# A change to a kernel

A Trainium2 kernel in raw Bass. Each change is traced through the code before it is run; then its result is given, and at the end why.

## The inputs

From the reference program:

~~~python
D_MODEL = 1024
BATCH = 1
SEQ = 512
DEPTH = 2
GRID_W = 64
CTX_LEN = 256
HEAD_DIM = 64
ROPE_THETA = 10000.0
Q_BLOCK = 128
RMS_EPS = 1e-6
H_A = 8
NOPE_A = 64
ROPE_A = 32
V_A = 64
Q_LORA = 384
KV_LORA = 256
H_B = 8
KV_B = 2
G_B = H_B // KV_B
AB_IN = Q_LORA + KV_LORA + ROPE_A + H_B * HEAD_DIM + 2 * KV_B * HEAD_DIM
AB_OUT = H_A * V_A + H_B * HEAD_DIM
H_C = 16
WIN_R = 8
WIN_C = 16
C_WIDTH = H_C * HEAD_DIM
N_GROUPS = 4
EXPERTS_PER_GROUP = 8
N_EXPERTS = N_GROUPS * EXPERTS_PER_GROUP
TOP_K = 2
D_EXPERT = 512
MOE_BLOCK = 128
N_EVEN = (DEPTH + 1) // 2
N_ODD = DEPTH // 2
RET_HEADS = 4
RET_HEAD_DIM = 128
RET_CHUNK = 128
DSA_HEADS = 8
DSA_HEAD_DIM = 64
DSA_PATTERNS = ((128, 1), (512, 4), (2048, 16))
DSA_BLOCK = 128
T5_BUCKETS = 32
T5_MAX_DIST = 2048
MLSTM_HEADS = 4
MLSTM_HEAD_DIM = 256
MLSTM_CHUNK = 128
MLSTM_CONV = 4
D_FF = 2816
FFN_CONV = 3
LN_EPS = 1e-5
DEEPNORM_ALPHA = (2.0 * DEPTH) ** 0.25
DEEPNORM_BETA = (8.0 * DEPTH) ** -0.25
N_ODD_2 = DEPTH // 2
def setup_inputs(seed=0):
    out = dict(first_inputs(seed))
    for name, value in second_inputs(seed + 1).items():
        if name != "x":
            out[name + "_2"] = value
    return out
def setup_inputs(seed=0):
    import zlib
    import numpy as np
    out = dict(_drawn_inputs(seed))
    spreads = {}
    factors = {'norm_mix': 2.919,
     'mla_q_norm': 5.634,
     'mla_kv_norm': 3.095,
     'gqa_q_norm': 6.619,
     'gqa_k_norm': 6.248,
     'na_rpb': 8.0,
     'moe_b_rg': 8.0,
     'moe_b_re': 4.073,
     'rel_bias_2': 6.45,
     'odd_conv_w_2': 5.348,
     'ffn_conv_b_2': 8.0}
    for name, (base, spread) in spreads.items():
        noise = np.random.default_rng([zlib.crc32(name.encode()), seed]).standard_normal(out[name].shape)
        drawn = base * np.exp(spread * noise) if base else spread * noise
        out[name] = __import__('jax').numpy.asarray(drawn.astype(out[name].dtype))
    for name, factor in factors.items():
        out[name] = (out[name] * factor).astype(out[name].dtype)
    return out
~~~

## The kernel

This version passes the check below. Parts that the changes do not touch are left out, as marked.

~~~python
import math
from contextlib import ExitStack
import numpy as np
import concourse.bass as bass
from concourse import mybir
F32 = mybir.dt.float32
I32 = mybir.dt.int32
ACT = mybir.ActivationFunctionType
ALU = mybir.AluOpType
AX = mybir.AxisListType
PART = 128
BANK = 512
D = 1024
DC = D // PART
CTX, SEQ = 256, 512
TOK = CTX + SEQ
CTX_T, SEQ_T, TOK_T = CTX // PART, SEQ // PART, TOK // PART
LAT = slice(CTX, TOK)
DEPTH = 2
GRID_W = 64
ROWS = SEQ // GRID_W
H_A, NOPE_A, ROPE_A, V_A, Q_LORA, KV_LORA = 8, 64, 32, 64, 384, 256
QK_A = NOPE_A + ROPE_A
H_B, KV_B, HEAD = 8, 2, 64
AB_IN = Q_LORA + KV_LORA + ROPE_A + H_B * HEAD + 2 * KV_B * HEAD
H_C, WIN_R, WIN_C = 16, 8, 16
REL_R, REL_C = 2 * WIN_R - 1, 2 * WIN_C - 1
N_GROUPS, PER_GROUP, N_EXPERTS, D_EXPERT = 4, 8, 32, 512
# ... lines 29 to 31 left out
DSA_H = 8
# ... lines 33 to 40 left out
PARAM_BLOCKS = (
# ... lines 42 to 49 left out
    at = {}
    for b, entries in enumerate(PARAM_BLOCKS):
        r = 0
        for name, rows in entries:
# ... lines 54 to 62 left out
    return np.repeat(ang.T, 2, axis=0).astype(np.float32)
# ... lines 64 to 115 left out
class NormJob:
    def __init__(self, n, src, dst, gain, bias):
        self.n, self.src, self.dst, self.gain, self.bias = n, src, dst, gain, bias
class Load:
    def __init__(self, slot, source, ring, after):
        self.slot, self.source, self.ring, self.after = slot, source, ring, after
class Product:
    def __init__(self, operands, shape, take, load):
        self.operands, self.shape, self.take, self.load = operands, shape, take, load
class QueryGroup:
    def __init__(self, tiles, first):
        self.tiles, self.first = tiles, first
class Link:
    def __init__(self, eng, sem):
        self.eng, self.sem, self.n = eng, sem, 0
# ... lines 131 to 134 left out
def scope(nc, ctx, tag):
# ... lines 136 to 141 left out
    def sb(name, shape, dt=F32):
        return ctx.enter_context(nc.sbuf_tensor(f"{tag}_{name}", shape, dt))
    def ps(name, shape):
        return ctx.enter_context(nc.psum_tensor(f"{tag}_{name}", shape, F32))
    def sem(name):
        sems.append(nc.alloc_semaphore(f"{tag}_{name}"))
        return sems[-1]
    return sb, ps, sem
def load_stage(nc, A, K, P):
    with ExitStack() as ctx:
        sb, ps, sem = scope(nc, ctx, "load")
        tokens = sb("tokens", [PART, TOK_T, D])
        rows = sb("rows", [PART, len(PARAM_BLOCKS), PART])
# ... lines 155 to 183 left out
        def take(n):
            if n < TOK_T * 2:
                t, half = n // 2, n % 2
                return P.x[:, half * 4:half * 4 + 4, t * PART:(t + 1) * PART], turned[n % 4][:]
            b = n - TOK_T * 2
            return P.cols[:, b * PART:b * PART + used[b]], turned[n % 4][:, 0, 0:used[b]]
# ... lines 190 to 239 left out
def conditioning_stage(nc, A, P):
# ... lines 241 to 243 left out
    with ExitStack() as ctx:
        sb, ps, sem = scope(nc, ctx, "ada")
        slab = [sb(f"slab{s}", [PART, DC, BANK]) for s in range(SLOTS_IN)]
        rows = sb("rows", [2, DEPTH, 6 * D])
# ... lines 248 to 287 left out
        def _(dve):
# ... lines 289 to 301 left out
            nc.vector.tensor_scalar(P.gq_gain[:], P.cols[:, at:at + 1], HEAD ** -0.5, None, ALU.mult).then_inc(scaled, 1)
def norm_stage(nc, P, tag, jobs, eps, inv_n, sums=None, center=False):
    sums = P.ones if sums is None else sums
    C = max(len(j.src) for j in jobs)
    with ExitStack() as ctx:
        sb, ps, sem = scope(nc, ctx, tag)
# ... lines 308 to 317 left out
        def _(act):
            for n, j in enumerate(jobs):
                if n >= n_sq:
                    act.wait_ge(summed, n - n_sq + 1)
                for c, src in enumerate(j.src):
                    if center:
                        act.wait_ge(centered, first[n] + c + 1)
                    nc.scalar.activation(squares[n % n_sq][:, c, 0:j.n], j.dst[c] if center else src, ACT.Square).then_inc(squared, 1)
# ... lines 326 to 328 left out
                nc.scalar.activation(root[n % 2][:, 0:j.n], total[n % 2][:, 0:j.n], ACT.Sqrt, scale=inv_n,
                                     bias=P.eps[:, eps:eps + 1]).then_inc(rooted, 1)
                if j.bias is not None:
                    for c, dst in enumerate(j.dst):
                        act.wait_ge(scaled, first[n] + c + 1)
                        nc.scalar.activation(dst, dst, ACT.Identity, bias=j.bias[c]).then_inc(shifted, 1)
# ... lines 335 to 351 left out
        def _(dve):
            for n, j in enumerate(jobs):
                if center:
                    dve.wait_ge(mean_ready, n + 1)
                    for c, src in enumerate(j.src):
                        nc.vector.scalar_tensor_tensor(j.dst[c], mean[n % 2][:, 0:j.n], -inv_n, src, ALU.mult, ALU.add).then_inc(centered, 1)
# ... lines 358 to 365 left out
def modulate_jobs(P, l, which, spans):
    return [NormJob(
        n=t.stop - t.start,
        src=[P.x[:, c, t] for c in range(DC)],
        dst=[P.h[:, c, t] for c in range(DC)],
        gain=[P.scale[:, l, which, c, w:w + 1] for c in range(DC)],
        bias=[P.mod[:, l, 3 * which * DC + c, w:w + 1] for c in range(DC)],
    ) for t, w in spans]
def product_stage(nc, P, tag, loads, products, engines=("act", "dve"), banks=8):
    with ExitStack() as ctx:
        sb, ps, sem = scope(nc, ctx, tag)
        bank = [ps(f"bank{b}", [PART, BANK]) for b in range(banks)]
        rings = sorted({ld.ring for ld in loads})
        loaded = {r: sem(f"loaded{r}") for r in rings}
# ... lines 380 to 383 left out
        arrivals = []
# ... lines 385 to 387 left out
        def _(sp):
            for ld in loads:
                if ld.after is not None:
                    sp.wait_ge(ready, ld.after + 1)
                sp.dma_start(ld.slot, ld.source).then_inc(loaded[ld.ring], 16)
        def result(n):
            p = products[n]
            p0, rows, cols = p.shape
            return bank[n % banks][p0:p0 + rows, 0:cols]
        @block.tensor
        def _(pe):
            have = -1
            for n, p in enumerate(products):
                while have < p.load:
                    have += 1
                    pe.wait_ge(loaded[loads[have].ring], arrivals[have])
                if n >= banks:
                    m = n - banks
                    pe.wait_ge(taken[engines[m % E]], m // E + 1)
                for k, (lhs_t, rhs) in enumerate(p.operands):
                    last = nc.tensor.matmul(result(n), lhs_t, rhs, start=k == 0, stop=k == len(p.operands) - 1)
                last.then_inc(ready, 1)
        if "act" in engines:
            @block.scalar
            def _(act):
                for n in range(engines.index("act"), len(products), E):
                    act.wait_ge(ready, n + 1)
                    products[n].take("act", result(n)).then_inc(taken["act"], 1)
        if "dve" in engines:
            @block.vector
            def _(dve):
                for n in range(engines.index("dve"), len(products), E):
                    dve.wait_ge(ready, n + 1)
                    products[n].take("dve", result(n)).then_inc(taken["dve"], 1)
def copy_to(nc, dst, scale=None):
    def take(engine, result):
        if engine == "act":
            return nc.scalar.activation(dst, result, ACT.Copy, scale=1.0 if scale is None else scale)
        if scale is None:
            return nc.vector.tensor_copy(dst, result)
        return nc.vector.tensor_scalar(dst, result, scale, None, ALU.mult)
    return take
def add_scaled(nc, x, gate):
    def take(engine, result):
        return nc.vector.scalar_tensor_tensor(x, result, gate, x, ALU.mult, ALU.add)
    return take
def add_deep(nc, x):
    def take(engine, result):
        return nc.vector.scalar_tensor_tensor(x, x, ALPHA, result, ALU.mult, ALU.add)
    return take
def load(slot, source, ring=0, after=None):
    return Load(slot, source, ring, after)
def product(operands, shape, take, load=0):
    return Product(operands, shape, take, load)
def wide(t):
    return [slice(0, CTX), slice(CTX, TOK)] if t == TOK else [LAT]
def rows_of(w):
    return w.rearrange("(c p) n -> p c n", p=PART)
def rope_stage(nc, P, tag, K, items, spread=None):
    with ExitStack() as ctx:
        sb, ps, sem = scope(nc, ctx, tag)
# ... lines 449 to 481 left out
        if spread:
            @block.scalar
            def _(act):
                act.wait_ge(rotated, len(items))
# ... lines 486 to 494 stand in the diff
            with eng.Fori(0, run.pairs - 1) as i:
                body(run, i, run, i + 1)
        body(run, run.pairs - 1, runs[r + 1] if r + 1 < len(runs) else None, 0)
def attention_stage(nc, P, tag, runs, groups, n_keys):
    steps = [(g, t) for g, grp in enumerate(groups) for t in range(len(grp.tiles))]
    NT, G = len(steps), len(groups)
# ... lines 501 to 507 stand in the diff
    if biased:
        per_tile = [len(runs[0].bias(0, u // NT, steps[u % NT][1])) for u in range(U)]
# ... lines 510 to 517 stand in the diff
        probs_t = [[sb(f"probs_t{s}{g}", [PART, KC if len(grp.tiles) > 2 else CTX_T, len(grp.tiles) * PART])
                    for g, grp in enumerate(groups)] for s in range(2)]
        top = sb("top", [PART, 2])
        mass = sb("mass", [PART, 2])
        share = sb("share", [PART, 2])
        scores = [ps(f"scores{n}", [PART, 2 * BANK]) for n in range(2)]
        turned = ps("turned", [PART, 2 * BANK])
        mixed = [ps(f"mixed{n}", [PART, BANK]) for n in range(2)]
        staged = [sem(f"staged{s}") for s in range(2)]
# ... lines 527 to 530 left out
        block = ctx.enter_context(nc.Block())
        def ahead(run, i, after, j, u):
            if u + 2 < U:
                return run, i, u + 2
            return None if after is None else (after, j, u + 2 - U)
# ... lines 536 to 545 stand in the diff
                    stage_head(run, i, s)
            for r, run in enumerate(runs):
                if r == 0:
                    for s in range(2):
                        stage_head(run, 0, s)
# ... lines 551 to 556 left out
        def _(pe):
            pe.sem_inc(turned_ready, 2)
            def score(run, i, u):
                s, n = u // NT, u % NT
                g, t = steps[n]
# ... lines 562 to 573 stand in the diff
                def turn(u):
                    g, t = steps[u % NT]
                    keys = groups[g].tiles[t][1]
                    pe.wait_ge(probs_ready, n_turn * U + u + 3)
                    pe.wait_ge(turned_taken, n_turn * U + u + 1)
                    for c in range(keys // PART):
# ... lines 580 to 582 left out
                def mix(m, u):
# ... lines 584 to 586 left out
                    pe.wait_ge(turned_taken, n_turn * U + u + 2)
                    pe.wait_ge(mixed_taken, n_turn * V + m + 1)
# ... lines 589 to 596 left out
                for u in range(U):
# ... lines 598 to 600 left out
                    turn(u)
                    if waiting is not None:
                        mix(m, waiting)
                        m, waiting = m + 1, None
                    g, t = steps[u % NT]
# ... lines 606 to 611 stand in the diff
        @block.scalar
        def _(act):
            act.sem_inc(turned_taken, 1)
            act.sem_inc(mixed_taken, 2)
            if not biased:
                act.sem_inc(scores_free, 2)
            def exponent(run, i, u):
                g, t = steps[u % NT]
                keys = groups[g].tiles[t][1]
# ... lines 621 to 628 left out
                if not biased:
                    act.wait_ge(exp_ready, n_tile + 1)
                    act.sem_inc(scores_free, 1)
            def body(run, i, after, j):
                n_turn = i + run.before
                def copy_turned(u):
                    s, n = u // NT, u % NT
                    g, t = steps[n]
                    keys = groups[g].tiles[t][1]
                    act.wait_ge(turned_ready, n_turn * U + u + 3)
                    nc.scalar.activation(probs_t[s][g][:, 0:keys // PART, t * PART:(t + 1) * PART],
                                         turned[:, 0:keys].rearrange("p (c q) -> p c q", q=PART), ACT.Copy).then_inc(turned_taken, 1)
                def take(m):
                    s, g = m // G, m % G
                    act.wait_ge(mixed_ready, n_turn * V + m + 1)
                    n = len(groups[g].tiles) * PART
                    nc.scalar.activation(run.out(i, s, groups[g].tiles[0][0], n), mixed[m % 2][s * HEAD:(s + 1) * HEAD, 0:n],
                                         ACT.Copy).then_inc(mixed_taken, 1)
                waiting = False
                m = 0
                for u in range(U):
# ... lines 650 to 657 left out
                    waiting = t == len(groups[g].tiles) - 1
# ... lines 659 to 663 left out
        def _(dve):
            if biased:
                dve.sem_inc(scores_free, 2)
            dve.sem_inc(probs_ready, 2)
            def find_top(run, i, u):
                s, n = u // NT, u % NT
                g, t = steps[n]
                keys = groups[g].tiles[t][1]
                n_turn = i + run.before
                dve.wait_ge(scores_ready, n_turn * U + u + 1)
                src = scores[u % 2]
                if biased:
                    dve.wait_ge(probs_ready, n_turn * U + u + 1)
                    src = raised[u % 2]
                    for at, w, table in run.bias(i, s, t):
                        dst, raw = src[:, at:at + w], scores[u % 2][:, at:at + w]
                        if table is None:
                            nc.vector.tensor_copy(dst, raw).then_inc(biased_ready, 1)
# ... lines 682 to 685 left out
                        else:
                            nc.vector.tensor_tensor(dst, raw, table, ALU.add).then_inc(biased_ready, 1)
                    dve.wait_ge(biased_ready, n_turn * bias_steps[U - 1] + bias_steps[u])
                    dve.sem_inc(scores_free, 1)
                nc.vector.tensor_reduce(top[:, u % 2:u % 2 + 1], src[:, 0:keys], AX.X, ALU.max, negate=True).then_inc(top_ready, 1)
            def body(run, i, after, j):
                n_turn = i + run.before
                def normalise(u):
                    g, t = steps[u % NT]
                    keys = groups[g].tiles[t][1]
                    dve.wait_ge(exp_ready, n_turn * U + u + 1)
                    nc.vector.reciprocal(share[:, u % 2:u % 2 + 1], mass[:, u % 2:u % 2 + 1]).then_inc(share_ready, 1)
                    dve.wait_ge(share_ready, n_turn * U + u + 1)
                    dve.wait_ge(turned_ready, n_turn * U + u + 1)
                    nc.vector.tensor_scalar(probs[u % 2][:, 0:keys], raised[u % 2][:, 0:keys], share[:, u % 2:u % 2 + 1], None,
                                            ALU.mult).then_inc(probs_ready, 1)
                for u in range(U):
                    normalise(u)
# ... lines 704 to 709 stand in the diff
def latent_mixer(nc, A, K, P):
    with ExitStack() as ctx:
        sb, _, _ = scope(nc, ctx, "l0")
        qa = sb("qa", [QK_A, H_A, TOK])
# ... lines 714 to 720 stand in the diff
            sb, _, _ = scope(nc, low, "low")
            QC, KVC = Q_LORA // PART, KV_LORA // PART
            cq, ckv = sb("cq", [PART, QC, TOK]), sb("ckv", [PART, KVC, TOK])
            kr = sb("kr", [QK_A, TOK])
            with ExitStack() as wide_in:
                sb, _, _ = scope(nc, wide_in, "ab_in")
                GROUPS = ((0, 640), (640, AB_IN))
# ... lines 728 to 751 stand in the diff
                                            (0, PART, KV_B * HEAD), copy_to(nc, gv[:, t, :]), 1))
                product_stage(nc, P, "ab_in", loads, products)
            def norm_jobs(x, chunks, gain):
                return [NormJob(n=t.stop - t.start, src=[x[:, c, t] for c in cs], dst=[x[:, c, t] for c in cs],
                                        gain=[gain(c) for c in cs], bias=None) for t in spans for cs in chunks]
            def col(name):
                return lambda c: P.cols[:, P.col[name] + c:P.col[name] + c + 1]
# ... lines 759 to 765 stand in the diff
                wq = sb("wq", [PART, QC, H_A * QK_A])
                wkv = sb("wkv", [PART, KVC, H_A * (NOPE_A + V_A)])
                loads = [load(wq[:], rows_of(A["mla_w_q_up"][0]), 0), load(wkv[:], rows_of(A["mla_w_kv_up"][0]), 1)]
                products = []
                for h in range(H_A):
                    for t in spans:
# ... lines 772 to 774 left out
                for h in range(H_A):
                    at = h * (NOPE_A + V_A)
                    for t in spans:
                        n = t.stop - t.start
                        products.append(product([(wkv[:, c, at:at + NOPE_A], ckv[:, c, t]) for c in range(KVC)],
                                                (0, NOPE_A, n), copy_to(nc, ka[0:NOPE_A, h, t]), 1))
                wv = wkv[:].rearrange("p c (h e) -> p c h e", h=H_A)
                for t in range(TOK_T):
                    products.append(product([(ckv[:, c, t * PART:(t + 1) * PART], wv[:, c, :, NOPE_A:]) for c in range(KVC)],
                                            (0, PART, H_A * V_A), copy_to(nc, va[:, t, :]), 1))
                product_stage(nc, P, "ab_up", loads, products)
# ... lines 786 to 792 stand in the diff
            return QueryGroup(tiles=[(q0 + t * PART, keys) for t in range(tiles)], first=lambda c: 0)
        groups = [group(0, CTX_T, CTX), group(CTX, SEQ_T, TOK)]
# ... lines 795 to 825 stand in the diff
BLOCKS_MAX = N_EXPERTS + extra_blocks(TOK)
def expert_stage(nc, A, K, P, l, first_tok):
    n_tok = TOK - first_tok
    NT = n_tok // PART
    EXTRA = extra_blocks(n_tok)
# ... lines 831 to 833 left out
    with ExitStack() as ctx:
        sb, _, sem = scope(nc, ctx, tag)
# ... lines 836 to 848 left out
        def route():
            with ExitStack() as ctx:
# ... lines 851 to 884 left out
                def _(sp):
                    sp.dma_start(w_route[:, :, 0:N_GROUPS], rows_of(A["moe_w_rg"][l])).then_inc(consts_in, 16)
                    sp.dma_start(w_route[:, :, N_GROUPS:], rows_of(A["moe_w_re"][l])).then_inc(consts_in, 16)
# ... lines 888 to 891 left out
                    for s in range(2):
                        expert_weights(sp, s, bass.ds(s, 1))
                        sp.dma_start(w_down[s][:], rows_of(A["moe_w_down"][l, s])).then_inc(down_in[s], 16)
# ... lines 895 to 941 left out
                def _(dve):
# ... lines 943 to 962 left out
                    groups, experts = logits[:, :, 0:N_GROUPS], logits[:, :, N_GROUPS:]
# ... lines 964 to 1015 left out
        def blocks_run():
            with ExitStack() as ctx:
# ... lines 1018 to 1024 left out
                HALF = DC // 2
# ... lines 1026 to 1257 left out
def clear_stage(nc, P):
    with ExitStack() as ctx:
        sb, _, sem = scope(nc, ctx, "clear")
        zero = sb("zero", [SLOTS, D])
        zeroed, cleared = sem("zeroed"), sem("cleared")
# ... lines 1263 to 1272 left out
def streamed(nc, w, slots, first_product):
    loads = []
# ... lines 1275 to 1281 left out
def feature_slab(nc, products, slab, x, dst, spans, load_index, scale=None):
# ... lines 1283 to 1288 left out
        at = first_tok + t * PART
        products.append(product([(x[:, c, at:at + PART], slab[:, c, :]) for c in range(DC)], (0, PART, BANK),
                                copy_to(nc, dst(t)), load_index))
def window_tables(nc, A, K, P, tag, rpb_cols, heads, table):
    H = heads.stop - heads.start
    J = REL_R - 1
    PER = 4
    with ExitStack() as ctx:
        sb, ps, sem = scope(nc, ctx, tag)
# ... lines 1298 to 1308 left out
        def _(pe):
            pe.wait_ge(consts_in, 32)
            for n in range(GRID_W // PER):
                if n >= 2:
                    pe.wait_ge(taken, n - 1)
                for c in range(PER):
                    at = GRID_W - 1 - (n * PER + c)
                    for odd in range(2):
                        rows = slice(odd * GRID_W, (odd + 1) * GRID_W)
# ... lines 1318 to 1321 left out
        def _(dve):
            dve.wait_ge(consts_in, 32)
            for n in range(GRID_W // PER):
                dve.wait_ge(picked_ready, n + 1)
                cols = slice(n * PER, (n + 1) * PER)
                nc.vector.tensor_tensor(table[:, cols].rearrange("p c h j -> p c (h j)"), view(n).rearrange("p c h j -> p c (h j)"),
                                        outside[:, cols].unsqueeze(2).to_broadcast([PART, PER, H * J]), ALU.add).then_inc(taken, 1)
def neighbourhood_mixer(nc, A, K, P):
    with ExitStack() as ctx:
        sb, _, _ = scope(nc, ctx, "na")
# ... lines 1332 to 1335 left out
        with ExitStack() as low:
            sb, _, _ = scope(nc, low, "na_in")
            slots = [sb(f"slab{n}", [PART, DC, BANK]) for n in range(3)]
            loads, used = streamed(nc, A["na_w_in"][0], slots, 0)
# ... lines 1340 to 1371 left out
        P.o = P.h
        groups = [QueryGroup(tiles=[(t * PART, TOK) for t in range(SEQ_T)], first=lambda c: 0)]
        HALF = H_C // 2
        for part in range(2):
            with ExitStack() as low:
                sb, _, _ = scope(nc, low, f"win{part}")
                table = sb("table", [PART, GRID_W, HALF, REL_R - 1])
# ... lines 1379 to 1394 stand in the diff
def final_norm(nc, P):
    at = P.col["norm_final"]
    norm_stage(nc, P, "final", lat_norm_job(P, lambda c: P.cols[:, at + c:at + c + 1], None), 0, 1.0 / D)
def layer_norm(nc, P, l, which):
    g, b = (P.col[n] + (2 * l + which) * DC for n in ("ln_g_2", "ln_b_2"))
    norm_stage(nc, P, f"ln{l}{which}", lat_norm_job(P, lambda c: P.cols[:, g + c:g + c + 1], lambda c: P.cols[:, b + c:b + c + 1]),
               1, 1.0 / D, center=True)
def retention_stage(nc, K, P, q, k, v, y):
    with ExitStack() as ctx:
        sb, ps, sem = scope(nc, ctx, "ret")
        decay = sb("decay", [PART, RET_H, SEQ])
        weighted = [sb(f"weighted{n}", [PART, SEQ]) for n in range(2)]
        scores = [ps(f"scores{n}", [PART, BANK]) for n in range(2)]
# ... lines 1408 to 1449 left out
def gate_stage(nc, P, tag, y, gate, func, dst):
    n_chunks = y.shape[1]
    with ExitStack() as ctx:
        _, _, sem = scope(nc, ctx, tag)
# ... lines 1454 to 1460 left out
        def _(dve):
            for c in range(n_chunks):
                dve.wait_ge(opened, c + 1)
                nc.vector.tensor_tensor(dst(c), y[:, c, :], gate[:, c, :], ALU.mult).then_inc(done, 1)
def distance_tables(nc, A, K, P, table):
    SPAN = SEQ + PART
    with ExitStack() as ctx:
        sb, ps, sem = scope(nc, ctx, "dist")
        by_bucket, seen = sb("by_bucket", [T5_BUCKETS, SPAN]), sb("seen", [PART, SEQ])
        bias, bias_wide = sb("bias", [T5_BUCKETS, DSA_H]), sb("bias_wide", [T5_BUCKETS, DSA_H, PART])
        rows = [sb(f"rows{n}", [PART, SPAN]) for n in range(2)]
# ... lines 1472 to 1474 left out
        back = sem("back")
# ... lines 1476 to 1478 left out
        def _(sp):
            sp.dma_start(bias[:], A["rel_bias_2"]).then_inc(ins, 16)
            sp.dma_start(by_bucket[:], K["by_bucket"]).then_inc(ins, 16)
            sp.dma_start(seen[:], K["seen"]).then_inc(ins, 16)
            for h in range(DSA_H):
                sp.wait_ge(rows_ready, h + 1)
                sp.dma_start(P.t_dram[h].rearrange("(p y) -> p y", p=PART), rows[h % 2][:]).then_inc(out[h % 2], 16)
# ... lines 1486 to 1500 left out
        def _(dve):
            dve.wait_ge(ins, 48)
            nc.vector.tensor_copy(bias_wide[:], bias[:].unsqueeze(2).to_broadcast([T5_BUCKETS, DSA_H, PART])).then_inc(widened, 1)
            for h in range(DSA_H):
# ... lines 1505 to 1507 left out
                nc.vector.tensor_copy(rows[h % 2][:], acc[h % 2][:].rearrange("p b n -> p (b n)")[:, 0:SPAN]).then_inc(rows_ready, 1)
            dve.wait_ge(back, 16 * DSA_H)
            nc.vector.tensor_tensor(table[:], table[:], seen[:].unsqueeze(1).to_broadcast([PART, DSA_H, SEQ]), ALU.add).then_inc(added, 1)
def even_mixer(nc, A, K, P):
    with ExitStack() as ctx:
        sb, _, _ = scope(nc, ctx, "even")
# ... lines 1514 to 1516 left out
        qkd = sb("qkd", [PART, DSA_H, SEQ])
        vd = sb("vd", [PART, SEQ_T, DSA_H * HEAD])
        lat = [(LAT, slice(0, SEQ))]
        with ExitStack() as low:
            sb, _, _ = scope(nc, low, "even_in")
            slots = [sb(f"slab{n}", [PART, DC, BANK]) for n in range(3)]
            loads, used = streamed(nc, A["even_w_in_2"][0], slots, 0)
# ... lines 1524 to 1534 left out
        with ExitStack() as low:
# ... lines 1536 to 1539 left out
            norm_stage(nc, P, "head_norm", jobs, 1, 1.0 / RET_D, center=True)
            gate_stage(nc, P, "ret_gate", y, g, ACT.Silu, lambda c: P.o[:, c, LAT])
        with ExitStack() as low:
            sb, _, _ = scope(nc, low, "even_d")
            table = sb("table", [PART, DSA_H, SEQ])
# ... lines 1545 to 1557 stand in the diff
    with ExitStack() as ctx:
        sb, _, sem = scope(nc, ctx, "conv")
        summed, done = sem("summed"), sem("done")
        block = ctx.enter_context(nc.Block())
        def tap(k, c):
# ... lines 1563 to 1577 left out
def memory_gates(nc, A, K, P, raw_i, raw_f, key_log, minus_top, floor):
    with ExitStack() as ctx:
        sb, ps, sem = scope(nc, ctx, "gates")
        bias_i, bias_f = sb("bias_i", [ML_H, 1]), sb("bias_f", [ML_H, 1])
        row = sb("row", [ML_H, ML_H, PART])
        log_f, minus, low, tail, run, u, g, f_g = (sb(n, [ML_H, SEQ]) for n in ("log_f", "minus", "low", "tail", "run", "u", "g", "f_g"))
# ... lines 1584 to 1618 left out
        def _(act):
# ... lines 1620 to 1622 left out
            nc.scalar.activation(tail[:], tail[:], ACT.Ln, bias=ones[:, 0:1]).then_inc(tail_done, 1)
# ... lines 1624 to 1639 left out
def memory_stage(nc, K, P, q, k, v, gate_o, key_log, minus_top, floor):
    DCH = ML_D // PART
    with ExitStack() as ctx:
        sb, ps, sem = scope(nc, ctx, "mem")
# ... lines 1644 to 1648 left out
        part = [sb(f"part{n}", [PART, SEQ]) for n in range(DCH)]
        scores = [ps(f"scores{n}", [PART, BANK]) for n in range(2)]
# ... lines 1651 to 1724 left out
def odd_mixer(nc, A, K, P):
    with ExitStack() as ctx:
        sb, _, _ = scope(nc, ctx, "odd")
# ... lines 1728 to 1734 left out
        with ExitStack() as mid:
            sb, _, _ = scope(nc, mid, "odd_raw")
            raw = sb("raw", [PART, QK, SEQ])
            with ExitStack() as low:
# ... lines 1739 to 1742 left out
                WIDE = 4 * ML_H * ML_D
                loads, used = streamed(nc, w[:, 0:WIDE], slots, 0)
# ... lines 1745 to 1762 left out
def ffn_stage(nc, A, P, l):
    tag = f"ffn{l}"
    PAIRS = FC // 2
    with ExitStack() as ctx:
        sb, _, _ = scope(nc, ctx, tag)
# ... lines 1768 to 1823 left out
        with ExitStack() as down:
# ... lines 1825 to 1835 left out
            def _(sp):
# ... lines 1837 to 1840 left out
                with sp.Fori(1, TURNS) as i:
                    for s in range(RING):
                        sp.wait_ge(acc_step, i * RING + s + 2 - RING)
                        sp.dma_start(slab[s][:], w[bass.ds((i * RING + s + 1) * PART, PART), :]).then_inc(slab_in[s], 16)
# ... lines 1845 to 1866 left out
def store_stage(nc, P, out):
    with ExitStack() as ctx:
        sb, ps, sem = scope(nc, ctx, "store")
        rows = [sb(f"rows{n}", [PART, D]) for n in range(2)]
# ... lines 1871 to 1885 left out
        def _(act):
            for t in range(SEQ_T):
# ... lines 1888 to 1890 left out
                nc.scalar.activation(rows[t % 2][:, 0:BANK], turned[t % 2][0][:], ACT.Copy).then_inc(act_done, 1)
        @block.vector
        def _(dve):
            for t in range(SEQ_T):
# ... lines 1895 to 1897 left out
                nc.vector.tensor_copy(rows[t % 2][:, BANK:], turned[t % 2][1][:]).then_inc(dve_done, 1)
        @block.sync
        def _(sp):
            for t in range(SEQ_T):
                sp.wait_ge(act_done, t + 1)
                sp.wait_ge(dve_done, t + 1)
                sp.dma_start(out[0, t * PART:(t + 1) * PART, :], rows[t % 2][:]).then_inc(stored[t % 2], 16)
            for n in range(2):
                sp.wait_ge(stored[n], 16 * (SEQ_T // 2))
class Place:
    def __init__(self, col):
        self.col = col
# ... lines 1910 to 1916 left out
        sem = ctx.enter_context(nc.semaphore("dbg"))
# ... lines 1918 to 1925 left out
def build(nc, A, K, out):
    with ExitStack() as ctx:
        sb, _, _ = scope(nc, ctx, "all")
        P = Place(col=param_columns())
        P.x = sb("x", [PART, DC, TOK])
        P.h = sb("h", [PART, DC, TOK])
        P.cols = sb("cols", [PART, len(PARAM_BLOCKS) * PART])
        P.cond = sb("cond", [PART, DC, 2])
        P.mod = sb("mod", [PART, DEPTH, 6 * DC, 2])
        P.scale = sb("scale", [PART, DEPTH, 2, DC, 2])
        P.gq_gain = sb("gq_gain", [PART, 1])
        P.eps = sb("eps", [PART, 2])
        P.ident, P.ones, P.half_ones = (sb(n, [PART, PART]) for n in ("ident", "ones", "half_ones"))
        P.h_dram = nc.dram_tensor("h_rows", [TOK, D], F32, kind="Internal").ap()
        P.t_dram = nc.dram_tensor("t_rows", [DSA_H, PART * (SEQ + PART)], F32, kind="Internal").ap()
        P.y_dram = nc.dram_tensor("y_rows", [BLOCKS_MAX * SLOTS, D], F32, kind="Internal").ap()
        P.pool_sems = [[nc.alloc_semaphore(f"pool{l}_{n}") for n in range(5)] for l in range(DEPTH)]
        both = [(slice(0, CTX), 1), (LAT, 0)]
        try:
            load_stage(nc, A, K, P)
            conditioning_stage(nc, A, P)
            norm_stage(nc, P, "mod0", modulate_jobs(P, 0, 0, both), 0, 1.0 / D)
            probe(nc, "mod0", [P.x[:], P.h[:]])
            latent_mixer(nc, A, K, P)
# ... lines 1950 to 1956 stand in the diff
            expert_stage(nc, A, K, P, 0, 0)
            probe(nc, "moe0", [P.x[:]])
            norm_stage(nc, P, "mod1", modulate_jobs(P, 1, 0, both), 0, 1.0 / D)
            neighbourhood_mixer(nc, A, K, P)
            out_stage(nc, P, "na_out", A["na_w_out"][0], wide(SEQ), lambda j, t: add_scaled(nc, P.x[:, j, t], P.mod[:, 1, 2 * DC + j, 0:1]))
# ... lines 1962 to 1983 left out
    arrays, A, K = {}, {}, {}
# ... lines 1985 to 1993 left out
~~~

## The check

Each version is built for the chip and then run in the instruction-level simulator with its race detector on. The run must end, and the outputs must be finite and agree with the reference within bounds. A version can fail by a data race, a semaphore race, a deadlock, NaN or inf, wrong values, a read of memory that it has not written, or a refusal by the build. The simulator fills memory that was never written with NaN and refuses most reads of bytes that still belong to an earlier tile. The race detector takes semaphore waits and drains, with what follows from them, as order. Queue order serves between TensorE's matmuls and transposes, except in the row-tile case below; on another engine it does not order a compute instruction's write after an earlier compute instruction's read, whatever the distance. It also counts as data races, when nothing orders them, two engines on one PSUM bank and 32-partition quadrant, reads included; two matmuls from different row tiles of one tiling mode into one bank and quadrant; and two Pool instructions in which different Q7 cores both read or both write the same 16 partitions, the cores being counted from each operand's start partition. A wait on an engine's compute instruction covers its earlier compute instructions. Most reads of SBUF or PSUM bytes last written under another tensor's name are refused, padding included.

## Change 1, to the kernel above

~~~diff
--- before.py
+++ after.py
@@ -486,9 +486,12 @@
                 for src, dst in spread:
                     nc.scalar.activation(dst, src, ACT.Copy).then_inc(copied, 1)
 class HeadPairs:
-    def __init__(self, width, pairs, sources, out, bias=None):
-        self.width, self.pairs, self.sources, self.out, self.bias = width, pairs, sources, out, bias
+    def __init__(self, rows, halves, pairs, sources, keys, out, bias=None):
+        self.rows, self.halves, self.pairs, self.sources, self.keys, self.out, self.bias = rows, halves, pairs, sources, keys, out, bias
         self.before = 0
+        self.q = None
+    def own(self, s):
+        return slice(s * HEAD, (s + 1) * HEAD) if self.halves else slice(0, self.rows)
 def each_turn(eng, runs, body):
     for r, run in enumerate(runs):
         if run.pairs > 1:
@@ -501,7 +504,6 @@
     U, V = 2 * NT, 2 * G
     n_q = sum(len(g.tiles) for g in groups) * PART
     KC = n_keys // PART
-    width = max(run.width for run in runs)
     biased = runs[0].bias is not None
     for r in range(1, len(runs)):
         runs[r].before = runs[r - 1].before + runs[r - 1].pairs
@@ -510,8 +512,9 @@
         bias_steps = [sum(per_tile[:u + 1]) for u in range(U)]
     with ExitStack() as ctx:
         sb, ps, sem = scope(nc, ctx, tag)
-        q = [sb(f"q{s}", [width, n_q]) for s in range(2)]
-        k = [sb(f"k{s}", [width, n_keys]) for s in range(2)]
+        for r, run in enumerate(runs):
+            run.q = [sb(f"q{r}{s}", [run.rows, n_q]) for s in range(2)]
+        cleared = sem("cleared")
         v = [sb(f"v{s}", [PART, KC, HEAD]) for s in range(2)]
         probs = [sb(f"probs{n}", [PART, n_keys]) for n in range(2)]
         raised = [sb(f"raised{n}", [PART, n_keys]) for n in range(2)]
@@ -536,10 +539,9 @@
         @block.sync
         def _(sp):
             def stage_head(run, i, s):
-                rows_q, rows_k, vals = run.sources(i, s)
-                sp.dma_start(q[s][0:run.width, :], rows_q).then_inc(staged[s], 16)
-                sp.dma_start(k[s][0:run.width, :], rows_k).then_inc(staged[s], 16)
-                sp.dma_start(v[s][:], vals).then_inc(staged[s], 16)
+                queries, values = run.sources(i, s)
+                sp.dma_start(run.q[s][run.own(s), :], queries).then_inc(staged[s], 16)
+                sp.dma_start(v[s][:], values).then_inc(staged[s], 16)
             def stage_pair(run, i):
                 for s in range(2):
                     sp.wait_ge(mixed_taken, (i + run.before) * V + (s + 1) * G - V + 2)
@@ -562,12 +564,12 @@
                 query, keys = groups[g].tiles[t]
                 n_turn = i + run.before
                 if n == 0:
-                    pe.wait_ge(staged[s], n_turn * 48 + 48)
+                    pe.wait_ge(staged[s], n_turn * 32 + 32)
                 pe.wait_ge(scores_free, n_turn * U + u + 1)
                 for at in range(0, keys, BANK):
                     w = min(BANK, keys - at)
-                    last = nc.tensor.matmul(scores[u % 2][:, at:at + w], q[s][0:run.width, query:query + PART],
-                                            k[s][0:run.width, at:at + w], start=True, stop=True)
+                    last = nc.tensor.matmul(scores[u % 2][:, at:at + w], run.q[s][:, query:query + PART], run.keys(i, s)[..., at:at + w],
+                                            start=True, stop=True)
                 last.then_inc(scores_ready, 1)
             def body(run, i, after, j):
                 n_turn = i + run.before
@@ -606,6 +608,7 @@
                     if t == len(groups[g].tiles) - 1:
                         waiting = u
                 mix(m, waiting)
+            pe.wait_ge(cleared, 2 * len(runs))
             score(runs[0], 0, 0)
             score(runs[0], 0, 1)
             each_turn(pe, runs, body)
@@ -704,6 +707,12 @@
                     coming = ahead(run, i, after, j, u)
                     if coming:
                         find_top(*coming)
+            for run in runs:
+                for s in range(2):
+                    if run.halves:
+                        nc.vector.memset(run.q[s][run.own(1 - s), :], 0.0).then_inc(cleared, 1)
+                    else:
+                        dve.sem_inc(cleared, 1)
             find_top(runs[0], 0, 0)
             find_top(runs[0], 0, 1)
             each_turn(dve, runs, body)
@@ -714,7 +723,7 @@
         ka = sb("ka", [QK_A, H_A, TOK])
         va = sb("va", [PART, TOK_T, H_A * V_A])
         gq = sb("gq", [PART, H_B // 2, TOK])
-        gk = sb("gk", [PART, KV_B, TOK])
+        gk = sb("gk", [PART, TOK])
         gv = sb("gv", [PART, TOK_T, KV_B * HEAD])
         spans = wide(TOK)
         with ExitStack() as low:
@@ -728,24 +737,26 @@
                 wt = sb("w", [PART, DC, AB_IN])
                 loads = [load(wt[:, :, a:b], rows_of(A["ab_w_in"][0])[:, :, a:b], ring=n) for n, (a, b) in enumerate(GROUPS)]
                 products = []
-                def feature_rows(at, rows, p0, dst, t):
-                    products.append(product([(wt[:, c, at:at + rows], P.h[:, c, t]) for c in range(DC)],
-                                            (p0, rows, t.stop - t.start), copy_to(nc, dst), 0 if at + rows <= 640 else 1))
+                def feature_rows(columns, p0, dst, t, n_load):
+                    rows = int(np.prod(columns(0).shape[1:]))
+                    products.append(product([(columns(c), P.h[:, c, t]) for c in range(DC)],
+                                            (p0, rows, t.stop - t.start), copy_to(nc, dst), n_load))
+                def span(at, rows):
+                    return lambda c: wt[:, c, at:at + rows]
                 for t in spans:
                     for j in range(QC):
-                        feature_rows(j * PART, PART, 0, cq[:, j, t], t)
+                        feature_rows(span(j * PART, PART), 0, cq[:, j, t], t, 0)
                     for j in range(KVC):
-                        feature_rows(Q_LORA + j * PART, PART, 0, ckv[:, j, t], t)
+                        feature_rows(span(Q_LORA + j * PART, PART), 0, ckv[:, j, t], t, 0)
+                at_q = Q_LORA + KV_LORA + ROPE_A
+                heads = H_B // KV_B
+                def head_pair(j):
+                    return lambda c: wt[:, c, at_q:at_q + H_B * HEAD].rearrange("p (k h e) -> p h k e", k=KV_B, e=HEAD)[:, j]
                 for t in spans:
-                    at = Q_LORA + KV_LORA
-                    feature_rows(at, ROPE_A, NOPE_A, kr[NOPE_A:QK_A, t], t)
-                    at += ROPE_A
-                    for j in range(H_B // 2):
-                        feature_rows(at + j * PART, PART, 0, gq[:, j, t], t)
-                    at += H_B * HEAD
-                    for j in range(KV_B):
-                        for p0 in (0, HEAD):
-                            feature_rows(at + j * HEAD, HEAD, p0, gk[p0:p0 + HEAD, j, t], t)
+                    feature_rows(span(Q_LORA + KV_LORA, ROPE_A), NOPE_A, kr[NOPE_A:QK_A, t], t, 1)
+                    for j in range(heads):
+                        feature_rows(head_pair(j), 0, gq[:, j, t], t, 1)
+                    feature_rows(span(at_q + H_B * HEAD, PART), 0, gk[:, t], t, 1)
                 at = AB_IN - KV_B * HEAD
                 for t in range(TOK_T):
                     products.append(product([(P.h[:, c, t * PART:(t + 1) * PART], wt[:, c, at:AB_IN]) for c in range(DC)],
@@ -759,7 +770,7 @@
             norm_stage(nc, P, "norm_q", norm_jobs(cq, [range(QC)], col("mla_q_norm")), 0, 1.0 / Q_LORA)
             norm_stage(nc, P, "norm_kv", norm_jobs(ckv, [range(KVC)], col("mla_kv_norm")), 0, 1.0 / KV_LORA)
             norm_stage(nc, P, "norm_gq", norm_jobs(gq, [[c] for c in range(H_B // 2)], lambda c: P.gq_gain[:]), 0, 1.0 / HEAD, P.half_ones)
-            norm_stage(nc, P, "norm_gk", norm_jobs(gk, [[c] for c in range(KV_B)],
+            norm_stage(nc, P, "norm_gk", norm_jobs(gk[:].unsqueeze(1), [[0]],
                                                    lambda c: P.cols[:, P.col["gqa_k_norm"]:P.col["gqa_k_norm"] + 1]), 0, 1.0 / HEAD, P.half_ones)
             with ExitStack() as up:
                 sb, _, _ = scope(nc, up, "ab_up")
@@ -786,7 +797,7 @@
             items = [(kr[NOPE_A:QK_A, LAT], NOPE_A, ROPE_A, "a")]
             items += [(qa[:, h, LAT], 0, QK_A, "a") for h in range(H_A)]
             items += [(gq[:, c, LAT], 0, PART, "b") for c in range(H_B // 2)]
-            items += [(gk[:, c, LAT], 0, PART, "b") for c in range(KV_B)]
+            items += [(gk[:, LAT], 0, PART, "b")]
             spread = [(kr[NOPE_A:QK_A, :], ka[NOPE_A:QK_A, h, :]) for h in range(H_A)]
             rope_stage(nc, P, "rope", K, items, spread)
         def group(q0, tiles, keys):
@@ -795,31 +806,38 @@
         P.o = P.h
         def source_a(i, s):
             h = i * 2 + s
-            return (qa[:, bass.ds(h, 1), :], ka[:, bass.ds(h, 1), :], va[:, :, bass.ds(h * V_A, V_A)])
+            return qa[:, bass.ds(h, 1), :], va[:, :, bass.ds(h * V_A, V_A)]
         def out_a(i, s, q0, n):
             return P.o[s * HEAD:(s + 1) * HEAD, bass.ds(i, 1), q0:q0 + n]
-        runs = [HeadPairs(QK_A, H_A // 2, source_a, out_a)]
-        for kv in range(KV_B):
-            per = H_B // 2 // KV_B
-            def source_b(i, s, kv=kv):
-                r = slice(s * HEAD, (s + 1) * HEAD)
-                return (gq[r, bass.ds(i + kv * per, 1), :], gk[r, kv, :], gv[:, :, kv * HEAD:(kv + 1) * HEAD])
-            def out_b(i, s, q0, n, kv=kv):
-                return P.o[s * HEAD:(s + 1) * HEAD, bass.ds(i + H_A // 2 + kv * per, 1), q0:q0 + n]
-            runs.append(HeadPairs(HEAD, per, source_b, out_b))
-        attention_stage(nc, P, "attn", runs, groups, TOK)
-def out_stage(nc, P, tag, w, spans, take):
+        def source_b(i, s):
+            return gq[s * HEAD:(s + 1) * HEAD, bass.ds(i, 1), :], gv[:, :, s * HEAD:(s + 1) * HEAD]
+        def out_b(i, s, q0, n):
+            return P.o[s * HEAD:(s + 1) * HEAD, bass.ds(i + H_A // 2, 1), q0:q0 + n]
+        attention_stage(nc, P, "attn", [
+            HeadPairs(QK_A, False, H_A // 2, source_a, lambda i, s: ka[:, bass.ds(i * 2 + s, 1), :], out_a),
+            HeadPairs(PART, True, H_B // 2, source_b, lambda i, s: gk[:], out_b),
+        ], groups, TOK)
+def ab_out_pieces(wt, w, cols):
+    rows = w[H_A * V_A:, cols].rearrange("(k h e) n -> k e h n", k=KV_B, e=HEAD)
+    return [(wt[:, 0:H_A * V_A // PART, :], rows_of(w[0:H_A * V_A, cols]))] + [
+        (wt[k * HEAD:(k + 1) * HEAD, H_A * V_A // PART:, :], rows[k]) for k in range(KV_B)]
+def out_stage(nc, P, tag, w, spans, take, pieces=None):
     with ExitStack() as ctx:
         sb, _, _ = scope(nc, ctx, tag)
         HALF = D // 2
         wt = [sb(f"w{n}", [PART, DC, HALF]) for n in range(2)]
-        loads = [load(wt[n][:], rows_of(w)[:, :, n * HALF:(n + 1) * HALF], n) for n in range(2)]
+        loads, last_load = [], []
+        for n in range(2):
+            cols = slice(n * HALF, (n + 1) * HALF)
+            for slot, source in pieces(wt[n], w, cols) if pieces else [(wt[n][:], rows_of(w)[:, :, cols])]:
+                loads.append(load(slot, source, n))
+            last_load.append(len(loads) - 1)
         products = []
         for j in range(DC):
             n, at = divmod(j * PART, HALF)
             for t in spans:
                 products.append(product([(wt[n][:, c, at:at + PART], P.o[:, c, t]) for c in range(DC)],
-                                        (0, PART, t.stop - t.start), take(j, t), n))
+                                        (0, PART, t.stop - t.start), take(j, t), last_load[n]))
         product_stage(nc, P, tag, loads, products, engines=("dve",))
 def extra_blocks(n_tok):
     return (2 * n_tok - 2) // SLOTS
@@ -1379,16 +1397,17 @@
                 window_tables(nc, A, K, P, f"tab{part}", rpb_cols, slice(part * HALF, (part + 1) * HALF), table)
                 pair0 = part * HALF // 2
                 def source(i, s):
-                    r = slice(s * HEAD, (s + 1) * HEAD)
-                    return (q[r, bass.ds(i + pair0, 1), :], k[r, bass.ds(i + pair0, 1), :],
+                    return (q[s * HEAD:(s + 1) * HEAD, bass.ds(i + pair0, 1), :],
                             v[:, :, bass.ds((i + pair0) * 2 * HEAD + s * HEAD, HEAD)])
+                def keys(i, s):
+                    return k[:, bass.ds(i + pair0, 1), :]
                 def out(i, s, q0, n):
                     return P.o[s * HEAD:(s + 1) * HEAD, bass.ds(i + pair0, 1), CTX + q0:CTX + q0 + n]
                 def bias(i, s, t):
                     j0 = REL_R // 2 - 1 - 2 * t
                     rows = table[:, :, bass.ds(i * 2 + s, 1), j0:j0 + ROWS].rearrange("p c a r -> p (a r) c")
                     return [(0, CTX, None), (CTX, SEQ, rows)]
-                attention_stage(nc, P, f"attn_n{part}", [HeadPairs(HEAD, HALF // 2, source, out, bias)], groups, TOK)
+                attention_stage(nc, P, f"attn_n{part}", [HeadPairs(PART, True, HALF // 2, source, keys, out, bias)], groups, TOK)
 def lat_norm_job(P, gain, bias):
     return [NormJob(n=SEQ, src=[P.x[:, c, LAT] for c in range(DC)], dst=[P.x[:, c, LAT] for c in range(DC)],
                             gain=[gain(c) for c in range(DC)], bias=None if bias is None else [bias(c) for c in range(DC)])]
@@ -1545,13 +1564,14 @@
             distance_tables(nc, A, K, P, table)
             groups = [QueryGroup(tiles=[(t * PART, (t + 1) * PART) for t in range(SEQ_T)], first=lambda c: c)]
             def source(i, s):
-                r = slice(s * HEAD, (s + 1) * HEAD)
-                return (qkd[r, bass.ds(i, 1), :], qkd[r, bass.ds(i + DSA_H // 2, 1), :], vd[:, :, bass.ds(i * 2 * HEAD + s * HEAD, HEAD)])
+                return qkd[s * HEAD:(s + 1) * HEAD, bass.ds(i, 1), :], vd[:, :, bass.ds(i * 2 * HEAD + s * HEAD, HEAD)]
+            def keys(i, s):
+                return qkd[:, bass.ds(i + DSA_H // 2, 1), :]
             def out(i, s, q0, n):
                 return P.o[s * HEAD:(s + 1) * HEAD, bass.ds(i + RET_H, 1), CTX + q0:CTX + q0 + n]
             def bias(i, s, t):
                 return [(0, (t + 1) * PART, table[:, bass.ds(i * 2 + s, 1), SEQ - (t + 1) * PART:SEQ])]
-            attention_stage(nc, P, "attn_d", [HeadPairs(HEAD, DSA_H // 2, source, out, bias)], groups, SEQ)
+            attention_stage(nc, P, "attn_d", [HeadPairs(PART, True, DSA_H // 2, source, keys, out, bias)], groups, SEQ)
 def conv_stage(nc, P, x, y):
     n_chunks = x.shape[1]
     w = P.col["odd_conv_w_2"]
@@ -1950,7 +1970,8 @@
             probe(nc, "attn0", [P.o[:]])
             gate = lambda l, which, t: (lambda j, tt: P.mod[:, l, (3 * which + 2) * DC + j, t:t + 1])
             out_stage(nc, P, "ab_out", A["ab_w_out"][0], wide(TOK),
-                      lambda j, t: add_scaled(nc, P.x[:, j, t], P.mod[:, 0, 2 * DC + j, int(t.start == 0):int(t.start == 0) + 1]))
+                      lambda j, t: add_scaled(nc, P.x[:, j, t], P.mod[:, 0, 2 * DC + j, int(t.start == 0):int(t.start == 0) + 1]),
+                      ab_out_pieces)
             probe(nc, "mix0", [P.x[:]])
             clear_stage(nc, P)
             norm_stage(nc, P, "ffn0", modulate_jobs(P, 0, 1, both), 0, 1.0 / D)
~~~

### Trace

1. Hunks in order.
- `HeadPairs` gains `rows`, `halves`, `keys`, `q`, `own`.
- `attention_stage` replaces the shared `q`, `k` with per-run `run.q` of `[run.rows, n_q]` and adds semaphore `cleared`.
- `stage_head` issues two DMAs instead of three; the `staged` wait goes from 48 to 32 per turn.
- `score` reads `run.keys(i, s)` in place.
- PE waits on `cleared`; DVE memsets the unused halves.
- `gk` shrinks to `[PART, TOK]`.
- `feature_rows` takes column functions; query heads are paired j with 4+j.
- The `gk` norm and rope items become one each.
- Latent attention becomes two runs.
- `out_stage` gets `pieces`, so several loads per ring and `last_load`.
- The window and distance mixers pass `keys`; `build` passes `ab_out_pieces`.

2. Do the zeroed halves give the right scores? For s=0 `own(0)` is 0:64 and the memset covers `own(1)`, 64:128; for s=1 the reverse. The DMA and the memset touch disjoint partitions. A 128-row contraction adds zero times the other head's keys, and `gk`, the window `k` and `qkd` hold finite projected values there. For the first run `rows` is 96 and `own` is 0:96, so all of `q` is staged. Both operands start at partition 0.

3. Can PE pass `cleared` early? Latent: run 0 gives two `dve.sem_inc`, run 1 gives two memsets with `then_inc`, and the wait is 2*2=4. Four increments exist, so every one must have fired, both memset completions included. With one run the wait is 2 and both are memset completions. The DVE does this before `find_top`, which waits on scores, and needs nothing from PE. No cycle arises.

4. Staging counts. Turn 0: two DMAs on `staged[s]` give 32, wait 0*32+32. Turn 3: 128. Turn 7: 256, and two runs of four pairs give 8*32=256. A restage waits for `mixed_taken` of that head's previous turn: s=0, V=4, G=2, turn 1 gives 4+2-4+2=4, which is the initial 2 plus two mixes. A mix matmul follows that head's score matmuls on PE, and matmuls complete in program order, so the old `q` and `v` are finished with. Only one pair of DMAs is in flight per semaphore, and the wait asks for its full total.

5. Keys read in place. `ka[:, bass.ds(i * 2 + s, 1), :]` is `[96,1,768]`; slicing the last dim with `at=0,w=512` and `at=512,w=256` fits `scores`. Its step stays inside the partition, as the Trainium skill's SBUF page requires of later dims. `ka` is written in `ab_up` and by the rope spread, in earlier stages, and attention writes only `P.o`. Whether the builder takes `...` and a one-length middle dim here is not shown; an SBUF moving operand with further free dims is already seen in `wv[:, c, :, NOPE_A:]`.

6. Projection indices. `at_q`=384+256+32=672. `head_pair(j)` selects columns 672+k*256+j*64+e, shape `[128,2,64]`, so `rows`=128. j=0 gives heads 0 and 4; j=3 gives 3 and 7. These are columns 672 to 1183, all in the second load (640 on), index 1. Keys: 1184 to 1311, both KV heads in one product into `gk[:, t]`; values start at 1312. As a stationary operand this has two free dims, and the hardware pattern has room for them.

7. Norm and rope. `gk[:].unsqueeze(1)` indexed `[:, 0, t]` is `[128,n]`, and `half_ones` keeps the two 64-row sums apart. The gain column served duplicated halves before, and both halves still get the same kind of key. Rope now has 14 items, not 15; its counting lines are left out apart from `len(items)`, which follows.

8. Does output order match the weights? `out_b` writes chunk 4+i, half s, with head 4s+i. `ab_out_pieces` gives `wt[k*64+e, 4+h]` = row 512+k*256+h*64+e, which is head 4k+h. The two agree. Values use `gv` columns s*64, the right KV head. Slot and source are both `[64,4,512]` per k.

9. Loads in `out_stage`. With pieces there are three loads per half: indices 0,1,2 on ring 0 and 3,4,5 on ring 1, with `last_load=[2,5]`. All have `after=None`, so SP issues all six with no wait between them. Three DMAs then run together, each `.then_inc(loaded[ld.ring], 16)` on `loaded[0]`.
PE's first product has load 2 and runs
`while have < p.load: have += 1; pe.wait_ge(loaded[loads[have].ring], arrivals[have])`.
The lines that fill `arrivals` are left out, but as a per-ring running count they give 16, 32, 48, then 16, 32, 48.

10. Is the wait for 16 tied to one DMA? No. Load 0's sixteen increments, load 1's, or a mixture can bring `loaded[0]` to 16. The DMA page says DMAs from one issuer are not FIFO in completion, and warns that two in flight sharing a semaphore can satisfy an intermediate threshold. The same holds at 32. The data is safe, since no matmul runs before 48, when all three have landed. Yet the waits at 16 and 32 are executed, and each is a wait that different increments can meet. With one load per half, and in `ab_in` and `ab_up`, each ring carried a single load; `staged` and `ins` are awaited at full totals. This change puts unordered DMAs behind partial waits.

11. Space. Latent `q` takes 4*3072=12288 bytes, what `q` and `k` took; `gk` saves 3072. The other mixers lose `k`. No growth.

12. Weighing. The attention rewrite, head permutation and weight rows agree, and no deadlock or data race appears. What remains is the pair of partial waits on `loaded[0]`, repeated on `loaded[1]`, in `ab_out`; they arise on every schedule since nothing orders the three DMAs. The lesser risks are the builder refusing the ellipsis or the two-dim stationary operand, which would come sooner, at build. The forecast is a semaphore race in `out_stage`, with some doubt because the `arrivals` lines are not printed.

Verdict before the run: it fails with a semaphore race (chance of passing: 30 in 100).

### Result

The version was refused by the build.

~~~text
AssertionError: matmul: the stationary operand (lhsT) lowers to [[11520, 128], [256, 2], [1, 64]], which must be a [K, M] pattern with exactly one free dimension (got 3 dims including the partition dim); slice or rearrange lhsT so its free dims merge (the compiler back end: "RHS AP can only have one free dimension")
  line 1969, in build: latent_mixer(nc, A, K, P)
  line 764, in latent_mixer: product_stage(nc, P, "ab_in", loads, products)
  line 397, in product_stage: @block.tensor
  line 408, in _: last = nc.tensor.matmul(result(n), lhs_t, rhs, start=k == 0, stop=k == len(p.operands) - 1)
~~~

## Trying a fix

The message names a stationary operand of pattern [[11520, 128], [256, 2], [1, 64]]: 128 partitions, then two free dimensions, where only one is allowed. The changed line is `head_pair`. It takes heads j and 4+j from `wt`, two runs of HEAD = 64 columns lying 4*64 = 256 apart, which cannot merge. A repair must give each matmul one run and keep the pairing that `out_b` and `ab_out_pieces` need. Two 64-column products, written at partitions 0 and 64, do so without a permuted load, as the old key products did; other printed stationary slices keep one run. Behind this stands the fault of steps 9 and 10: three unordered loads per ring in `out_stage`, with waits likely at 16 and 32. A ring for each load ties every wait to one DMA.

~~~diff
--- before.py
+++ after.py
@@ -751,10 +751,10 @@
                 at_q = Q_LORA + KV_LORA + ROPE_A
                 heads = H_B // KV_B
-                def head_pair(j):
-                    return lambda c: wt[:, c, at_q:at_q + H_B * HEAD].rearrange("p (k h e) -> p h k e", k=KV_B, e=HEAD)[:, j]
                 for t in spans:
                     feature_rows(span(Q_LORA + KV_LORA, ROPE_A), NOPE_A, kr[NOPE_A:QK_A, t], t, 1)
                     for j in range(heads):
-                        feature_rows(head_pair(j), 0, gq[:, j, t], t, 1)
+                        for kv in range(KV_B):
+                            p0 = kv * HEAD
+                            feature_rows(span(at_q + (kv * heads + j) * HEAD, HEAD), p0, gq[p0:p0 + HEAD, j, t], t, 1)
                     feature_rows(span(at_q + H_B * HEAD, PART), 0, gk[:, t], t, 1)
                 at = AB_IN - KV_B * HEAD
@@ -831,5 +831,5 @@
             cols = slice(n * HALF, (n + 1) * HALF)
             for slot, source in pieces(wt[n], w, cols) if pieces else [(wt[n][:], rows_of(w)[:, :, cols])]:
-                loads.append(load(slot, source, n))
+                loads.append(load(slot, source, len(loads)))
             last_load.append(len(loads) - 1)
         products = []
~~~

Each query product now has a [128, 64] stationary slice and fills one half of a `gq` chunk, so the refusal should go; the bank rotation counts products by itself. In `ab_out` six rings replace two, each awaited at its full 16, at the cost of four more semaphores. The remaining risk is what the build hid: the ellipsis, the moving operand with a one-length dimension and a register offset, and the new DMA patterns. A pass is the likelier end. Chance of passing: 77 in 100.

The patched version passed the check.

The run confirms that one 64-column run per matmul clears the refusal, and that the ellipsis and the in-place keys build; the patched version was not run on a chip. The patch cures the fault. It gives up the single 128-column product per pair: eight query products per span, not four. Permuting columns in the loads of `wt` could keep it. The ring hunk rests on left-out `arrivals` lines and was not tested alone.

## Why change 1 failed

The deciding rule comes from the build's message: the weights of a matmul take one free dimension besides the partitions. Before the change each query product took `PART` adjacent columns of `wt`, so its slice was a single run whatever the head order.

On a chip. The build refuses this version, so no program exists and nothing reaches a chip.

The trace in hindsight. Step 6 found the shape `[128,2,64]` and closed it with "the hardware pattern has room for them", which assumes that any free dimensions an access pattern can encode are legal for weights. The precedent of step 5, `wv[:, c, :, NOPE_A:]`, was rightly given there for a moving operand; it shows nothing for `lhs_t`. Step 12 did name the refusal and said it would come sooner, yet ranked it as lesser.

The race of steps 9 and 10 was never run, since the build stopped first. If `arrivals` is the running count that step 9 supposes, it is likely real for the check: the increments of the other loads on the ring are ordered neither after the wait at 16 nor after the increments which that wait counted. The data would still be safe, as step 10 says, because the products wait for the full total. The patched version gives each load its own ring, so its pass does not show whether the race would have been reported. The recounts of `staged` at 32 per turn, `cleared` at 4 and 14 rope items hold.

To carry over. When a change gathers matmul weights through a rearranged view, write out the step and count of each free dimension of `lhsT` and check that they merge into one. A moving operand with more free dimensions is no precedent.
